# A change to a kernel

A Trainium2 kernel in raw Bass. Each change is traced through the code before it is run; then its result is given, and at the end why.

## The inputs

From the reference program:

~~~python
D_MODEL = 1024
BATCH = 1
SEQ = 256
DEPTH = 1
N_HEADS = 8
HEAD_DIM = 64
ATTN_WIDTH = N_HEADS * HEAD_DIM
ROPE_THETA = 10000.0
MOBA_BLOCK = 256
MOBA_TOPK = 3
Q_CHUNK = 64
SSM_GROUP_SIZE = 16
SSM_GROUPS = 32
SSM_WIDTH = SSM_GROUPS * SSM_GROUP_SIZE
SSM_STATE = 64
DT_MIN = 0.001
DT_MAX = 0.1
IN_WIDTH = SSM_WIDTH + 3 * ATTN_WIDTH + 2 * D_MODEL
N_EXPERTS = 32
TOP_K = 4
D_FF = D_MODEL
SWIGLU_ALPHA = 1.702
SWIGLU_LIMIT = 7.0
MOE_BLOCK = 128
NORM_EPS = 1e-6
NEG_INF = -1e30
DEPTH_2 = 2
NEG_INF_2 = -1e30
TINY = 1e-30
D_FF_2 = 2816
Q_BLOCK = 128
MLA_HEADS = 8
MLA_NOPE = 64
MLA_ROPE = 32
MLA_V = 64
MLA_Q_LORA = 256
MLA_KV_LORA = 128
GLA_HEADS = 4
GLA_DK = 64
GLA_DV = 128
GLA_GATE_RANK = 16
GLA_GATE_TAU = 16.0
GLA_CHUNK = 64
NSA_HEADS = 16
NSA_KV_GROUPS = 4
NSA_HEAD_DIM = 64
NSA_CMP_LEN = 32
NSA_CMP_STRIDE = 16
NSA_CMP_HIDDEN = 128
NSA_SEL_LEN = 64
NSA_TOP_N = 16
NSA_WINDOW = 512
NSA_Q_BLOCK = 64
NSA_FORCE_SCORE = 1e4
HY_IN = sum(HY_SPLITS)
def setup_inputs(seed=0):
    out = dict(first_inputs(seed))
    for name, value in second_inputs(seed + 1).items():
        if name != "x":
            out[name + "_2"] = value
    return out
def setup_inputs(seed=0):
    import zlib
    import numpy as np
    out = dict(_drawn_inputs(seed))
    spreads = {}
    factors = {'ffn_post_g': 3.179,
     'ssm_lam_re': 200.0,
     'b_gate': 8.0,
     'b_up': 8.0,
     'b_down': 8.0,
     'ffn_norm_2': 3.745,
     'mix_norm_2': 3.271,
     'mla_q_norm_2': 8.0,
     'mla_kv_norm_2': 8.0,
     'gla_b_a_2': 3.35,
     'gla_out_norm_2': 7.688,
     'nsa_pos_k_2': 21.42,
     'final_norm_2': 22.846,
     'nsa_pos_v_2': 23.142,
     'ssm_c_re': 4.657}
    for name, (base, spread) in spreads.items():
        noise = np.random.default_rng([zlib.crc32(name.encode()), seed]).standard_normal(out[name].shape)
        drawn = base * np.exp(spread * noise) if base else spread * noise
        out[name] = jnp.asarray(drawn.astype(out[name].dtype))
    for name, factor in factors.items():
        out[name] = (out[name] * factor).astype(out[name].dtype)
    return out
~~~

## The kernel

This version passes the check below. Parts that the changes do not touch are left out, as marked.

~~~python
from contextlib import ExitStack
import numpy as np
import concourse.bass as bass
from concourse import mybir
F32 = mybir.dt.float32
F32R = mybir.dt.float32r
BF16 = mybir.dt.bfloat16
I32 = mybir.dt.int32
ALU = mybir.AluOpType
ACT = mybir.ActivationFunctionType
AX_X = mybir.AxisListType.X
P = 128
S = 256
TT = S // P
D = 1024
# ... lines 16 to 19 left out
E = 32
TOP_K = 4
DFF = 1024
# ... lines 23 to 27 left out
MOE_SLOTS = 64
MOE_STEPS = 2
MOE_COLS = 512
MOE_PIECE = 4096
MOE_PIECES = 6
MOE_RING = 9
FIRST_EXPERT = 0
# ... lines 35 to 49 left out
HEADS, HD = 8, 64
# ... lines 51 to 78 left out
    at, out = 0, {}
# ... lines 80 to 83 left out
PARAM_AT, PARAM_W = offsets(PARAMS)
CONST_AT, CONST_W = offsets(CONSTS)
ANGLE_AT, ANGLE_W = offsets([(n, w) for n, _, _, w in ANGLES])
# ... lines 87 to 116 left out
    def wait(self, at=None):
        self.engine.wait_ge(self.sem, self.n if at is None else at)
# ... lines 119 to 124 left out
        self.src, self.lo, self.width, self.slot, self.at, self.free, self.sem, self.landed = src, lo, width, slot, at, free, sem, landed
class Batch:
    def __init__(self, q, k, v, out, low=None, first=True, last=True, gate=None, cmp=None):
        self.q, self.k, self.v, self.out, self.low, self.first, self.last, self.gate, self.cmp = q, k, v, out, low, first, last, gate, cmp
# ... lines 129 to 132 left out
    plan, order = {}, []
# ... lines 134 to 140 left out
        plan[name] = Item(src, width, slot, freed[slot], landed[slot])
# ... lines 142 to 155 left out
        plan[name] = Part(src, lo, width, slot, 2048 * sub, held[slot, sub], sems[slot, sub], count[slot, sub])
# ... lines 157 to 161 left out
        g, kt = divmod(i, KT)
# ... lines 163 to 181 left out
    before = list(order)
# ... lines 183 to 198 left out
    for at, j in enumerate(NSA_ORDER):
# ... lines 200 to 206 left out
def par(k, name, a=None, b=None):
    lo, hi = PARAM_AT[name]
    return k["params"][:, lo + (a or 0):(lo + b if b is not None else hi)]
def con(k, name, a=None, b=None):
    lo, hi = CONST_AT[name]
    return k["consts"][:, lo + (a or 0):(lo + b if b is not None else hi)]
# ... lines 213 to 224 left out
    k["vs"].mark(dve.tensor_tensor(k["cond"][:, KT:2 * KT], k["cond"][:, 0:KT], k["cond"][:, 2 * KT:3 * KT], ALU.mult))
# ... lines 226 to 236 left out
    it = k["plan"][f"ada{j}"]
    bank = k["ps"][(4, 0, 1)[g]]
    pe.wait_ge(k["landed"][it.slot], it.landed)
    for kk, kt in enumerate(ADA_PARTS[part]):
# ... lines 241 to 246 left out
    g, kt = divmod(i, KT)
    it = k["plan"][f"step{i}"]
# ... lines 249 to 251 left out
        at = it.at + c * 512
        mm = pe.matmul(bank[32 * c:32 * c + 32, :], k["cond"][:, KT + kt:KT + kt + 1].to_broadcast([P, 32]), k["ring"][it.slot][:, at:at + 512], start=kt == 0, stop=kt == KT - 1)
    mm.then_inc(s["ada_ready"], 1)
def ada_vector(k, dve, g):
    s, vs = k["sig"], k["vs"]
    if g == 0:
        it, at = k["plan"]["ada2"], 2 * ADA_GROUP
    else:
        it = k["plan"][f"tail{g}"]
        at = it.at
        dve.wait_ge(it.sem, it.landed)
    r, bank = k["ada_r"][:, g, :], k["ps"][(4, 0, 1)[g]]
    bias, gain = (k["ring"][it.slot][:, at + i * 512:at + (i + 1) * 512] for i in range(2))
    dve.wait_ge(s["ada_ready"], 3 + KT * g)
    vs.mark(dve.tensor_tensor(r, bank, bias, ALU.add))
    vs.wait()
    plus, times = (((64, 128), None), (None, (0, 64)), ((0, 64), (64, 128)))[g]
    if plus:
        lo, hi = plus
        vs.mark(dve.scalar_tensor_tensor(out=r[lo:hi, :], in0=r[lo:hi, :], scalar=1.0, in1=gain[lo:hi, :], op0=ALU.add, op1=ALU.mult))
    if times:
        lo, hi = times
        vs.mark(dve.tensor_tensor(r[lo:hi, :], r[lo:hi, :], gain[lo:hi, :], ALU.mult))
# ... lines 275 to 280 left out
        mm = pe.matmul(k["ps"][6][:, 4 * c:4 * c + 4], k["ada_r"][:, 0, c * P:(c + 1) * P], con(k, "ident")[:, 0:P:32], start=True, stop=True)
# ... lines 282 to 286 left out
def modulation(k, kt):
    at = 4 * (kt % 4) + kt // 4
# ... lines 289 to 295 stand in the diff
    pe.wait_ge(s["ada_rows"], g + 2)
    if i == 1:
        pe.wait_ge(s["wide_read"], 1)
    sel = con(k, "ident")[:, 32 * c:32 * c + 1].to_broadcast([P, P])
    pe.matmul(k["ps"][wide_bank(i)][:, :], sel, k["ada_r"][:, g + 1, :], start=True, stop=True).then_inc(s["wide_ready"], 1)
def ada_wide_scalar(k, act, i):
    s = k["sig"]
    g, c = WIDE_ROWS[i]
    at = (2 + 2 * g) * D + c * 512
    act.wait_ge(s["wide_ready"], i + 1)
    act.activation(k["rows"][:, at:at + 512], k["ps"][wide_bank(i)][:, :], ACT.Copy).then_inc(s["wide_read"], 1)
def angles_vector(k, dve):
    s = k["sig"]
    vs = k["vs"]
# ... lines 310 to 312 left out
    for name, col, freq, w in ANGLES:
        lo, hi = ANGLE_AT[name]
        vs.mark(dve.tensor_scalar(ang[:, lo:hi], con(k, freq), k["posf"][:, col:col + 1], None, ALU.mult))
# ... lines 316 to 325 left out
        vs.mark(dve.scalar_tensor_tensor(out=ang, in0=turns, scalar=-part, in1=ang, op0=ALU.mult, op1=ALU.add))
# ... lines 327 to 341 left out
def norm_stats_scalar(k, act, i):
    s = k["sig"]
    for t in range(TT):
        act.wait_ge(s["x_ready"], 2 * i + t + 1)
        act.activation(k["xn"][:, t, :], k["x"][:, t, :], ACT.Square, accum_out=k["ss"][:, t:t + 1]).then_inc(s["sumsq"], 1)
    act.wait_ge(s["meansq"], i + 1)
    act.activation(k["ss"][:, 2:4], k["ss"][:, 2:4], ACT.Sqrt).then_inc(s["root"], 1)
def stream_at(i):
    return 4 + 4 * (i - 2)
def stream_squares_scalar(k, act, i):
    s = k["sig"]
    for t in range(TT):
        act.wait_ge(s["x_ready"], stream_at(i) + 3 + t)
        act.activation(k["xn"][:, t, :], k["x"][:, t, :], ACT.Square, accum_out=k["ss"][:, t:t + 1]).then_inc(s["sumsq"], 1)
    act.wait_ge(s["meansq"], i + 1)
    act.activation(k["ss"][:, 2:4], k["ss"][:, 2:4], ACT.Sqrt).then_inc(s["root"], 1)
def token_scale_vector(k, dve, i, squared=False):
    s, vs = k["sig"], k["vs"]
    dve.wait_ge(s["sumsq"], 2 * i + 2)
    dve.tensor_scalar(k["ss"][:, 2:4], k["ss"][:, 0:2], 1.0 / D, EPS, ALU.mult, ALU.add).then_inc(s["meansq"], 1)
    dve.wait_ge(s["root"], i + 1)
    if squared:
        vs.mark(dve.reciprocal(k["ss"][:, 4:6], k["ss"][:, 2:4]))
        vs.wait()
        dve.tensor_tensor(k["ss"][:, 6:8], k["ss"][:, 4:6], k["ss"][:, 4:6], ALU.mult).then_inc(s["xn_ready"], 2)
    else:
        dve.reciprocal(k["ss"][:, 4:6], k["ss"][:, 2:4]).then_inc(s["xn_ready"], 2)
# ... lines 369 to 418 left out
def norm_rows_vector(k, dve, i):
    s = k["sig"]
    vs = k["vs"]
    dve.wait_ge(s["sumsq"], 2 * i + 2)
    dve.tensor_scalar(k["ss"][:, 2:4], k["ss"][:, 0:2], 1.0 / D, EPS, ALU.mult, ALU.add).then_inc(s["meansq"], 1)
# ... lines 424 to 426 left out
    for t in range(TT):
        dve.tensor_scalar(k["xn"][:, t, :], k["x"][:, t, :], k["ss"][:, 4 + t:5 + t], None, ALU.mult).then_inc(s["xn_ready"], 1)
# ... lines 429 to 460 left out
    for at, m in enumerate(steps):
        (j, t), kt = divmod(m // kts, 2), m % kts
        it = k["plan"][names[j]]
# ... lines 464 to 475 left out
        mm = pe.matmul(k["ps"][banks[u % len(banks)]][:, 0:n], src[:, kt, t * P:(t + 1) * P], k["ring"][it.slot][:, kt * n:(kt + 1) * n], start=kt == 0, stop=kt == kts - 1)
        if kt == kts - 1:
            mm.then_inc(s["proj_ready"], 1)
def project_read(k, eng, t, base, dsts, part=None, banks=(0, 1, 2, 3), norm=None):
    s = k["sig"]
    for j in part or range(len(dsts)):
# ... lines 482 to 488 left out
        scale = k["ss"][:, 4 + t:5 + t] if norm is not None else 1.0
        if t == 0:
            eng.activation(d, bank, ACT.Copy, scale=scale).then_inc(s["proj_act"], 1)
        elif norm is not None:
            eng.tensor_scalar(d, bank, scale, None, ALU.mult).then_inc(s["proj_dve"], 1)
# ... lines 494 to 502 left out
        self.names, self.ncols, self.base, self.norm, self.at, self.rooms, self.ready = names, ncols, base, norm, at, rooms, ready
# ... lines 504 to 513 left out
    it = k["plan"][e.names[j]]
    act.wait_ge(k["landed"][it.slot], it.landed)
    for sem, at in e.ready(k, j, half):
# ... lines 517 to 533 left out
        kt = 4 * half + kk
        h = [k[part][:, kt, t * P:(t + 1) * P] for part in ("hT_hi", "hT_lo")]
        w = [part(k, e, j, half)[:, kk * n:(kk + 1) * n] for part in (in_high, in_low)]
        mm = split_product(pe, k["ps"][u % 4][:, 0:n], h, w, kt == 0, kt == KT - 1)
# ... lines 538 to 545 left out
        for kt in range(4):
# ... lines 547 to 556 left out
    it = k["plan"]["w_u"]
# ... lines 558 to 560 left out
        for kt in range(KT):
# ... lines 562 to 564 left out
def rope_rotate(eng, steps, dst, src, nh, half, cos, sin, tmp):
# ... lines 566 to 568 left out
    lo, hi = src[:, :, 0:half], src[:, :, half:2 * half]
# ... lines 570 to 577 left out
def angle(k, table, name, p=P):
    lo, hi = ANGLE_AT[name]
    return table[0:p, lo:hi]
def ssm_prep_vector(k, dve):
    s, vs, w = k["sig"], k["vs"], k["ssm_small"]
# ... lines 583 to 606 left out
    s, vs, w = k["sig"], k["vs"], k["ssm_small"]
# ... lines 608 to 644 left out
    vs = k["vs"]
# ... lines 646 to 665 left out
def ssm_turns_scalar(k, act, q):
# ... lines 667 to 671 left out
    act.activation(b, b, ACT.Identity, bias=k["rounds"][:, 1:2]).then_inc(s["trig_turns"], 1)
def ssm_angles(k, dve, q):
    s, vs = k["sig"], k["vs"]
    time = con(k, "time")
# ... lines 676 to 680 left out
        vs.mark(dve.scalar_tensor_tensor(out=a[:, jj, :], in0=time, scalar=ssm_state(k, 6, q * SSM_Q + jj), in1=b[:, jj, :], op0=ALU.mult, op1=ALU.subtract))
    vs.wait()
    for jj in range(SSM_Q):
        vs.mark(dve.scalar_tensor_tensor(out=a[:, jj, :], in0=time, scalar=ssm_state(k, 7, q * SSM_Q + jj), in1=a[:, jj, :], op0=ALU.mult, op1=ALU.add))
# ... lines 685 to 695 left out
def ssm_trig_scalar(k, act, q):
# ... lines 697 to 699 left out
    act.activation(k["table"][:, q, 1, :, :], a, ACT.Sin, scale=TURN).then_inc(s["trig_done"], 1)
    k["acs"].mark(act.activation(b, a, ACT.Abs))
    k["acs"].wait()
    act.activation(k["table"][:, q, 0, :, :], b, ACT.Sin, scale=-TURN, bias=k["quarter"][:, 0:1]).then_inc(s["trig_done"], 1)
# ... lines 704 to 707 left out
    at = 4096 + 1024 * (i % 2)
# ... lines 709 to 712 left out
    s, vs = k["sig"], k["vs"]
# ... lines 714 to 723 left out
    s, vs = k["sig"], k["vs"]
# ... lines 725 to 734 left out
    s, vs = k["sig"], k["vs"]
# ... lines 736 to 765 left out
    lo = PARAM_AT["d_skip"][0]
# ... lines 767 to 770 left out
    it = k["plan"]["ssm_b"]
# ... lines 772 to 797 left out
        j, at = divmod(m, 2 * KT)
        half, t, kt = at // KT, at // 4 % 2, at // KT * 4 + at % 4
        it = k["plan"][f"qkv{2 * j + half}"]
# ... lines 801 to 805 left out
        lo = it.at + (kt % 4) * 512
        mm = pe.matmul(k["ps"][2 + u % 2][:, :], k["hT"][:, kt, t * P:(t + 1) * P], k["ring"][it.slot][:, lo:lo + 512], start=kt == 0, stop=kt == KT - 1)
# ... lines 808 to 825 left out
    it = k["plan"]["w_glu"]
# ... lines 827 to 853 left out
    k["vs"].mark(dve.tensor_tensor(y, y, k["ssm_sig"][:, b, :], ALU.mult))
    k["vs"].wait()
def rows_turn_tensor(k, pe, jobs):
    s = k["sig"]
    pe.wait_ge(s["rows_dve"], 2)
    pe.wait_ge(s["wide_read"], 2)
# ... lines 860 to 867 left out
def turn_read(k, eng, jobs, base, parity):
    s = k["sig"]
    for j, (dst, n, cols, *gain) in enumerate(jobs):
# ... lines 871 to 875 left out
        if parity == 0:
            eng.activation(dst, src, ACT.Copy, scale=gain[0] if gain else 1.0).then_inc(s["heads_T_act"], 1)
# ... lines 878 to 884 left out
        mm = pe.transpose(k["ps"][bank][0:n, col:col + p], src, con(k, "ident")[0:p, 0:p])
    mm.then_inc(k["sig"]["heads_T"], 1)
def turned_copy(k, eng, scalar, job, bank, ready):
# ... lines 888 to 891 left out
    if scalar:
        eng.activation(dst, src, ACT.Copy, scale=gain[0] if gain else 1.0).then_inc(s["heads_T_act"], 1)
# ... lines 894 to 911 left out
def attend_tensor(k, pe, batches, out_free=None, between=None, after=None, fill=None, single=False):
    s = k["sig"]
    fill = fill or {}
    mask, ident = k["mask_b"][:, 0, :], k["mask_b"][:, 1, :]
    def masks(u, banks):
        ends = [[banks[side][:, lo + keys - P:lo + keys] for side in range(2)] for lo, keys in ((0, P), (P, S))]
        if u.q(0, 0).shape[0] == HD:
            for end in ends:
                for half in range(2):
                    for side in range(2):
                        rows = slice(HD * side, HD * (side + 1))
# ... lines 923 to 932 left out
        for lo, keys, t in ((0, P, 0), (P, S, 1)):
# ... lines 934 to 976 left out
        if after is not None and n in after:
# ... lines 978 to 982 left out
    s, vs = k["sig"], k["vs"]
# ... lines 984 to 1013 left out
        if fill is not None and n in fill:
# ... lines 1015 to 1025 left out
def attend_scalar(k, act, batches, ending=None, single=False):
# ... lines 1027 to 1040 left out
    def out(u):
        act.wait_ge(s["o_ready"], u.pair + 1)
        act.activation(u.out, out_bank(k, u, single)[:, 0:S], ACT.Copy).then_inc(s["o_copied"], 1)
# ... lines 1044 to 1074 left out
        g, at = h // (NSA_H // NSA_G), 3 * h
# ... lines 1076 to 1092 left out
    lo = merge_columns(p)
    return k["ring"][k["plan"][merge_item(p)].slot][:, lo:lo + 2048]
def merge_low(k, p):
    slot, lo = k["plan"][merge_item(p)].slot, merge_columns(p)
# ... lines 1097 to 1104 left out
        it = k["plan"][f"merge0_{p}"]
        act.wait_ge(it.sem, it.landed)
    else:
        it = k["plan"][merge_item(p)]
# ... lines 1109 to 1118 left out
def rows_split_high(k, act, name, rows):
    act.activation(k[name + "_hi"][:, :, :], rows, ACT.Copy).then_inc(k["sig"]["in_w_hi"], 1)
def rows_split_low(k, dve, name, rows):
    s = k["sig"]
    dve.wait_ge(s["in_w_hi"], MERGE_AT[name])
    low_part(dve, k[name + "_lo"][:, :, :], rows, k[name + "_hi"][:, :, :]).then_inc(s["in_w_lo"], 1)
# ... lines 1125 to 1135 left out
def merge_part_tensor(k, pe, p):
    s = k["sig"]
    i, r = divmod(p, 3)
    rows = "m" if r < 2 else ("ys", "ya")[i % 2]
# ... lines 1140 to 1146 left out
    merge_split_ready(k, pe, "hT" if r < 2 else rows)
    merge_split_ready(k, pe, p)
    hi, lo = merge_high(k, p), merge_low(k, p)
    for kk in range(4):
        kt = 4 * (r % 2) + kk if r < 2 else kk
        w = [part[:, kk * 512:(kk + 1) * 512] for part in (hi, lo)]
        for t in range(TT):
# ... lines 1154 to 1157 left out
            h = [k[f"{rows}_{part}"][:, kt, t * P:(t + 1) * P] for part in ("hi", "lo")]
            mm = split_product(pe, k["ps"][merge_bank(i, r // 2, t)][:, :], h, w, kt == 0, kk == 3 and r > 0)
    mm.then_inc(s["merge_ready"], 1)
def first_gate_tensor(k, pe, p, rows, low):
    s = k["sig"]
    pe.wait_ge(s["in_w_hi"], MERGE_AT[p])
    if rows == "m_lo":
        pe.wait_ge(s["in_w_lo"], MERGE_AT["hT"])
# ... lines 1166 to 1172 stand in the diff
def first_gate_fill(k, pe):
    def lows():
        for p in range(2):
            first_gate_tensor(k, pe, p, "m_lo", False)
    return {
        ("turn", 0): lambda: first_gate_tensor(k, pe, 0, "m_hi", False),
        ("score", 3): lambda: first_gate_tensor(k, pe, 1, "m_hi", False),
        ("turn", 3): lows,
        "weigh": lambda: first_gate_tensor(k, pe, 0, "m_hi", True)}
def merge_turn_tensor(k, pe, c):
    s = k["sig"]
    pe.wait_ge(s["merged"], 4 * c + 4)
    for b in range(2):
        for kk in range(2):
            for t in range(TT):
                lo = (4 * c + 2 * b + kk) * P
                mm = pe.transpose(k["ps"][b][:, (2 * kk + t) * P:(2 * kk + t + 1) * P], k["xn"][:, t, lo:lo + P], con(k, "ident"))
# ... lines 1190 to 1213 left out
    s, vs = k["sig"], k["vs"]
# ... lines 1215 to 1226 left out
def mix_out_tensor(k, pe, half, t, c):
# ... lines 1228 to 1235 left out
    hi, lo = merge_high(k, f"out{2 * half + c}"), merge_low(k, f"out{2 * half + c}")
# ... lines 1237 to 1239 left out
        mm = split_product(pe, k["ps"][4 + 2 * half + t][:, :], h, w, c == 0 and kk == 0, c == 1 and kk == 3)
# ... lines 1241 to 1305 left out
        self.names, self.at, self.kts, self.base = names, at, kts, base
# ... lines 1307 to 1312 left out
def out_high(k, c, half, kt, n=1):
# ... lines 1314 to 1319 left out
def out_plain(k, c, half, kt, n=1):
    return k["ring"][k["plan"][c.names[half]].slot][:, kt * 512:(kt + n) * 512]
def out_low(k, c, half, kt, n=1):
# ... lines 1323 to 1326 left out
        it = k["plan"][name]
# ... lines 1328 to 1338 left out
    for kt in kts:
# ... lines 1340 to 1365 left out
def post_norm_scalar(k, act, sem, sem_at, src, done, base):
# ... lines 1367 to 1374 left out
    act.activation(k["ss"][:, 2:4], k["ss"][:, 2:4], ACT.Sqrt).then_inc(s["post_root"], 1)
def post_norm_vector(k, dve, src, done, base, row):
    s, vs = k["sig"], k["vs"]
# ... lines 1378 to 1381 left out
        vs.mark(dve.tensor_tensor(k["xn"][:, t, half * 512:(half + 1) * 512], src(half, t), g, ALU.mult))
# ... lines 1383 to 1385 left out
    vs.mark(dve.tensor_tensor(k["ss"][:, 0:2], k["ss4"][:, :, 0], k["ss4"][:, :, 1], ALU.add))
    vs.wait()
    dve.tensor_scalar(k["ss"][:, 2:4], k["ss"][:, 0:2], 1.0 / D, EPS, ALU.mult, ALU.add).then_inc(s["post_mean"], 1)
    gained(3)
    dve.wait_ge(s["post_root"], base + 1)
    vs.mark(dve.reciprocal(k["ss"][:, 4:6], k["ss"][:, 2:4]))
    vs.wait()
    for t in range(TT):
        dve.scalar_tensor_tensor(out=k["x"][:, t, :], in0=k["xn"][:, t, :], scalar=k["ss"][:, 4 + t:5 + t], in1=k["x"][:, t, :], op0=ALU.mult, op1=ALU.add).then_inc(s["x_ready"], 1)
def moe_norm_scalar(k, act):
# ... lines 1396 to 1402 left out
    act.activation(k["ss"][:, 2:4], k["ss"][:, 2:4], ACT.Sqrt).then_inc(s["post_root"], 1)
def moe_norm_vector(k, dve):
    s, vs = k["sig"], k["vs"]
    def cols(half):
        return slice(half * 512, (half + 1) * 512)
    def gained(t, half):
        dve.wait_ge(s["moe_done"], 2 * t + half + 1)
# ... lines 1410 to 1415 stand in the diff
    vs.mark(dve.tensor_tensor(k["ss"][:, 0:2], k["ss4"][:, :, 0], k["ss4"][:, :, 1], ALU.add))
    vs.wait()
    dve.tensor_scalar(k["ss"][:, 2:4], k["ss"][:, 0:2], 1.0 / D, EPS, ALU.mult, ALU.add).then_inc(s["post_mean"], 1)
    gained(0, 1)
    dve.wait_ge(s["post_root"], 2)
    vs.mark(dve.reciprocal(k["ss"][:, 4:6], k["ss"][:, 2:4]))
# ... lines 1422 to 1428 left out
class Unit:
    def __init__(self, n, p, at, width):
        self.n, self.p, self.at, self.width, self.light = n, p, at, width, width == 32
        self.first = self.last = None
class Event:
    def __init__(self, v, unit, i):
        self.v, self.unit, self.i = v, unit, i
        self.gate_parts = ((0, 2), (1, 3)) if unit.light else ((2 * i,), (2 * i + 1,))
        self.down_parts = (4, 5) if unit.light else (4 + i,)
        self.turn_at = self.down_at = v + 1
        self.begins, self.ends = i == 0, unit.light or i == 1
# ... lines 1440 to 1442 left out
        self.units, self.events = units, events
        self.slots = range(events[0].v, events[-1].v + 3)
        self.at = {e.v: e for e in events}
# ... lines 1446 to 1461 left out
def moe_plan():
    units, events, plan = [], [], []
# ... lines 1464 to 1481 left out
MOE_PLAN = moe_plan()
# ... lines 1483 to 1486 left out
def moe_stream():
    out, last = [], {}
    for a, plan in enumerate(MOE_PLAN):
# ... lines 1490 to 1497 left out
    first = [piece for piece in out if piece[:2] == (0, 0)]
# ... lines 1499 to 1525 left out
def router_gain(k, kt):
    at = 16 + 4 * (kt % 4) + kt // 4
    return k["fcol"][:, at:at + 1]
def router_shift(k, kt):
    at = 2 + 4 * (kt % 4) + kt // 4
    return k["fcol"][:, at:at + 1]
# ... lines 1532 to 1537 left out
    lo = PARAM_AT["router_w"][0]
    act.wait_ge(s["gcol_done"], 2)
    for kt in range(KT):
        ins = act.activation(k["wr"][:, kt * E:(kt + 1) * E], k["params"][:, lo + kt * E:lo + (kt + 1) * E], ACT.Copy, scale=router_gain(k, kt))
# ... lines 1542 to 1544 left out
    lo = PARAM_AT["router_w"][0]
    for kt in range(KT):
        mm = pe.matmul(k["ps"][3][:, 0:E], router_shift(k, kt).to_broadcast([P, P]), k["params"][:, lo + kt * E:lo + (kt + 1) * E], start=kt == 0, stop=kt == KT - 1)
    mm.then_inc(s["gcol_ready"], 1)
def router_stats_scalar(k, act):
    s = k["sig"]
    for t in range(TT):
        act.wait_ge(s["x_ready"], 2 + t + 1)
        act.activation(k["xn"][:, t, :], k["x"][:, t, :], ACT.Square, accum_out=k["ss"][:, t:t + 1]).then_inc(s["sumsq"], 1)
# ... lines 1554 to 1558 left out
    act.activation(k["ss"][:, 2:4], k["ss"][:, 2:4], ACT.Sqrt).then_inc(s["root"], 1)
    turned_copy(1)
def router_stats_vector(k, dve):
    s, vs = k["sig"], k["vs"]
# ... lines 1563 to 1572 left out
    dve.tensor_scalar(k["ss"][:, 2:4], k["ss"][:, 0:2], 1.0 / D, EPS, ALU.mult, ALU.add).then_inc(s["meansq"], 1)
    turned_copy(1)
    dve.wait_ge(s["root"], 2)
# ... lines 1576 to 1587 stand in the diff
        pe.wait_ge(s["x_ready"], 2 + t + 1)
        if t == 1:
# ... lines 1590 to 1599 left out
        for kt in range(KT):
            c = kt % 4
            mm = pe.matmul(k["ps"][4 + t][32 * c:32 * c + 32, 0:P], k["wr"][:, kt * E:(kt + 1) * E], k["hT"][:, kt, t * P:(t + 1) * P], start=kt < 4, stop=kt >= 4)
        mm.then_inc(s["router_pe"], 1)
    for t in range(TT):
# ... lines 1605 to 1610 stand in the diff
        pe.matmul(bank[:, 2 * E:3 * E], k["one_row"][:, :], k["chosen"][:, t, :], start=t == 0, stop=t == TT - 1)
    for t in range(TT):
# ... lines 1613 to 1619 left out
    pe.wait_ge(s["router_dve"], ROUTER_DVE["keys_ready"])
    pe.matmul(k["ps"][7][0:1, E:2 * E], con(k, "expert")[0:E, :], k["perm"][0:E, :], start=True, stop=True)
# ... lines 1622 to 1627 stand in the diff
            mm = pe.transpose(k["ps"][3][0:E, (2 * kind + t) * P:(2 * kind + t + 1) * P], rows[:, t, :], con(k, "ident"))
    mm.then_inc(s["router_pe"], 1)
def sort_sums_tensor(k, pe):
    s = k["sig"]
    pe.wait_ge(s["router_dve"], ROUTER_DVE["weights_T_done"])
    for kind in range(2):
        for t in range(TT):
            mm = pe.matmul(k["ps"][2][:, (2 * kind + t) * E:(2 * kind + t + 1) * E], k["wT"][0:E, kind, t * P:(t + 1) * P], k["perm"][0:E, :], start=True, stop=True)
    mm.then_inc(s["router_pe"], 1)
# ... lines 1637 to 1643 left out
def router_vector(k, dve):
    s, vs = k["sig"], k["vs"]
# ... lines 1646 to 1649 left out
    for t in range(TT):
        vs.mark(dve.scalar_tensor_tensor(out=lg[:, t, :], in0=k["ps"][6][:, t * E:(t + 1) * E], scalar=k["ss"][:, 4 + t:5 + t], in1=k["router_c"][:, :], op0=ALU.mult, op1=ALU.add))
    vs.wait()
    for t in range(TT):
        vs.mark(dve.max(out=k["top8"][:, t, :], in_=lg[:, t, :]))
# ... lines 1655 to 1665 left out
    vs.mark(dve.scalar_tensor_tensor(out=k["level"][:, :, :], in0=cum, scalar=TOP_K + 0.5, in1=k["level"][:, :, :], op0=ALU.is_lt, op1=ALU.mult))
# ... lines 1667 to 1679 left out
    dve.tensor_scalar(k["perm"][0:w, :], con(k, "pos_rank")[0:w, :], k["counts"][0:w, 2:3], None, ALU.is_equal).then_inc(s["router_dve"], 1)
    vs.mark(dve.tensor_scalar(k["perm_b"][0:w, :], con(k, "pos_rank")[0:w, :], k["counts"][0:w, 2:3], None, ALU.is_equal))
    dve.wait_ge(s["router_pe"], ROUTER_PE["places_ready 2"])
    for t in range(TT):
        vs.mark(dve.scalar_tensor_tensor(out=k["place"][:, t, :], in0=k["ps"][5][:, t * E:(t + 1) * E], scalar=1.0, in1=k["chosen"][:, t, :], op0=ALU.add, op1=ALU.mult))
    dve.wait_ge(s["router_pe"], ROUTER_PE["order_sum"])
# ... lines 1686 to 1693 stand in the diff
    vs.wait()
# ... lines 1695 to 1711 left out
def bias_split_vector(k, dve):
    s, vs = k["sig"], k["vs"]
    lo, hi = slice(E, 2 * E), slice(2 * E, 3 * E)
    dve.wait_ge(s["bias_loaded"], 48)
    b, r, parts = k["b_gu"], k["b_rest"], k["b_parts"]
# ... lines 1717 to 1725 left out
    dve.tensor_copy(parts[hi, :], r[hi, :]).then_inc(s["moe_bias"], 1)
# ... lines 1727 to 1736 left out
def router_scalar(k, act):
    s = k["sig"]
    act.wait_ge(s["router_dve"], ROUTER_DVE["router_in"])
    for t in range(TT):
        act.activation(k["wexp"][:, t, :], k["logits"][:, t, :], ACT.Exp, bias=k["stat"][:, 0, 2 + t:3 + t]).then_inc(s["router_exp"], 1)
# ... lines 1742 to 1785 left out
def sweeps_sync(k, sp):
# ... lines 1787 to 1789 left out
    with sp.If(flag > 0):
        for a in range(1, MOE_SWEEPS):
            moe_sync(k, sp, a)
        sp.wait_ge(s["moe_gu"], MOE_PLAN[-1].events[-1].v + 1)
        sp.wait_ge(s["moe_down"], MOE_PLAN[-1].events[-1].v + 1)
# ... lines 1795 to 1813 stand in the diff
    s = k["sig"]
    plan = MOE_PLAN[sweep]
    def gate_up(e, between):
        v, u = e.v, e.unit
        q, n = u.n // 2, u.width
        bank = k["ps"][v % 2]
        at = u.n % 2 * MOE_SLOTS
        x = k["xeT"][:, q % 2, :, at:at + n]
        tiles = [(i, h) for i in ((0, 1) if u.light else (e.i,)) for h in range(2)]
        pe.wait_ge(s["moe_xe_read"], gather_of(u) + 1)
        if v >= 2:
            pe.wait_ge(s["moe_hid_read"], v - 1)
        for kh in range(2):
            w = {j // 2: moe_piece(k, pe, sweep, u.p, j) for j in e.gate_parts[kh]}
# ... lines 1828 to 1836 left out
        if v == 0:
            pe.wait_ge(s["moe_bias"], 1)
# ... lines 1839 to 1841 left out
        mm.then_inc(s["moe_gu"], 1)
# ... lines 1843 to 1880 left out
    def bring_back(u, t):
# ... lines 1882 to 1886 left out
        if base == 4:
            pe.wait_ge(s["moe_xe_read"], gather_of(u) + 1)
# ... lines 1889 to 1894 left out
    if sweep > 0:
        pe.wait_ge(s["moe_added"], 2 * plan.units[0].n)
        gather_tensor(k, pe, gather_of(plan.units[0]))
# ... lines 1898 to 1905 stand in the diff
            for e in plan.turned(w):
# ... lines 1907 to 1916 left out
            bring_back(u, 1)
# ... lines 1918 to 1927 stand in the diff
            turn(e)
# ... lines 1929 to 1946 left out
def moe_flush_vector(k, dve, sweep, done):
    s = k["sig"]
    plan = MOE_PLAN[sweep]
    for w in plan.slots:
        if w not in plan.at:
            for u in plan.brought(w):
                for t in range(TT):
                    moe_add_vector(k, dve, plan, u, t, done if u is plan.units[-1] else s["moe_added"])
def moe_vector(k, dve, sweep, part="whole"):
    s, ms = k["sig"], k["ms"]
    plan = MOE_PLAN[sweep]
# ... lines 1958 to 1964 stand in the diff
                lo = u.n % 2 * MOE_SLOTS
                for t in range(TT):
                    ins = dve.tensor_scalar(k["ones"][:, t, lo:lo + MOE_SLOTS], con(k, "time", u.at, u.at + MOE_SLOTS), k["sorted"][:, 0, t, u.p:u.p + 1], k["ss"][:, 4 + t:5 + t], ALU.is_equal, ALU.mult)
        ins.then_inc(s["moe_ones"], 1)
    def weigh_tokens(u):
# ... lines 1970 to 1972 left out
        for t in range(TT):
            ins = dve.tensor_scalar(k["share"][:, t, :].rearrange("p (a b) -> p a b", a=times), slots(u.at, u.width, times), k["sorted"][:, 0, t, u.p:u.p + 1], k["sorted"][:, 1, t, u.p:u.p + 1], ALU.is_equal, ALU.mult)
        ins.then_inc(s["moe_weighed"], 1)
    def swiglu(e):
# ... lines 1977 to 1980 left out
        dve.wait_ge(s["moe_gu"], v + 1)
# ... lines 1982 to 1990 left out
        dve.tensor_tensor(k["moe_h"][:, v % 2, :], k["moe_up"][:, :], k["moe_sg"][:, :], ALU.mult).then_inc(s["moe_act"], 1)
# ... lines 1992 to 2002 stand in the diff
        if e is None:
            continue
# ... lines 2005 to 2035 stand in the diff
        act.wait_ge(s["moe_hid"], v + 1)
# ... lines 2037 to 2039 left out
    def sigmoid(e):
# ... lines 2041 to 2044 left out
        act.activation(k["moe_sg"][:, :], k["moe_gate"][:, :], ACT.Sigmoid, scale=ALPHA).then_inc(s["moe_sig"], 1)
# ... lines 2046 to 2057 left out
    if part != "tail":
        gathered(gather_of(plan.units[0]))
    for w in moe_slots(sweep, part):
        for e in plan.turned(w):
            turned(e)
        if w in plan.at:
            sigmoid(plan.at[w])
            if w == MOE_SECOND:
                bias_scalar(k, act)
            if ends and plan.at[w] is plan.events[-1]:
# ... lines 2068 to 2077 stand in the diff
def moe_ahead(k, sp, n):
    a, p, j = MOE_STREAM[n]
    sp.dma_start(k["pieces"][n][:, :], k["src"]["moe"][MOE_PIECES * FIRST_EXPERT + j, :, :]).then_inc(k["moe_landed"][n], 16)
def moe_sync(k, sp, sweep):
    s = k["sig"]
    e = {}
    for n in range(len(MOE_AHEAD), len(MOE_STREAM)):
        a, p, j = MOE_STREAM[n]
        if a != sweep:
# ... lines 2087 to 2093 left out
        elif n > MOE_RING:
            old = MOE_STREAM[n - MOE_RING]
            sp.wait_ge(s["moe_gu"] if old[2] < 4 else s["moe_down"], MOE_LAST[old] + 1)
# ... lines 2097 to 2099 left out
        if n == MOE_TAIL[0]:
            old = MOE_STREAM[MOE_TAIL[1] - MOE_RING]
            sp.wait_ge(s["moe_gu"] if old[2] < 4 else s["moe_down"], MOE_LAST[old] + 1)
# ... lines 2103 to 2314 left out
def final_scalar(k, act):
    s = k["sig"]
    for t in range(TT):
# ... lines 2318 to 2323 left out
        act.activation(k["ss"][:, 2 + t:3 + t], k["ss"][:, 2 + t:3 + t], ACT.Sqrt).then_inc(s["root"], 1)
def final_vector(k, dve):
# ... lines 2326 to 2332 left out
    def mean(t):
# ... lines 2334 to 2336 left out
        dve.tensor_scalar(k["ss"][:, 2 + t:3 + t], k["ss"][:, t:t + 1], 1.0 / D, EPS, ALU.mult, ALU.add).then_inc(s["meansq"], 1)
    def finish(t):
# ... lines 2339 to 2341 left out
        dve.tensor_scalar(k["xn"][:, t, :], k["xn"][:, t, :], k["ss"][:, 4 + t:5 + t], None, ALU.mult).then_inc(s["xn_ready"], 1)
# ... lines 2343 to 2601 left out
def gla_soft_scalar(k, act):
    s = k["sig"]
    act.wait_ge(s["gla_abs"], 1)
    act.activation(k["gla"][:, :, :], k["gla"][:, :, :], ACT.Exp, scale=-1.0).then_inc(s["gla_soft"], 1)
    act.wait_ge(s["gla_soft"], 1)
    act.activation(k["gla"][:, :, :], k["gla"][:, :, :], ACT.Ln, bias=1.0).then_inc(s["gla_soft"], 1)
def gla_exp_scalar(k, act):
# ... lines 2609 to 2611 left out
    act.activation(k["ge"][:, 1, :, :], k["gd"][:, :, :], ACT.Exp, scale=-1.0).then_inc(s["gla_exp"], 1)
    act.activation(k["ge"][:, 2, :, :], k["gb"][:, :, :], ACT.Exp).then_inc(s["gla_exp"], 1)
    act.activation(k["gdec"][:, :, :], k["gb"][:, :, CHUNK - 1:S:CHUNK], ACT.Exp).then_inc(s["gla_exp"], 1)
def gla_silu_scalar(k, act, t):
# ... lines 2616 to 2618 left out
    act.activation(k["rsig"][:, t, :], k["ps"][gla_silu_bank(t)][:, :], ACT.Sigmoid, scale=k["ss"][:, 4 + t:5 + t]).then_inc(s["gla_silu"], 1)
# ... lines 2620 to 2658 left out
def gla_turned_vector(k, dve):
    s = k["sig"]
    for b in range(2):
        dve.wait_ge(s["heads_T_act"], HY_HALF + 7 + b + 1)
        hi, lo = gla_turn_jobs(k)[1][b]
        low_part(dve, lo, k["ps"][b][:, :], hi).then_inc(s["heads_T_dve"], 1)
# ... lines 2665 to 2677 left out
def nsa_key_rows(k, eng, steps, t, w, done, tmp):
    cos, sin = angle(k, k["cos"], f"b{t}"), angle(k, k["sin"], f"b{t}")
    kd = k["kd"][:, t, w, :, :, :]
    rows = (k["nkv"], k["nwv"])[w]
# ... lines 2682 to 2850 left out
def program(nc, src, out):
    ctx = ExitStack()
    with ctx:
# ... lines 2854 to 2863 left out
        def place(stack, name, shape, dt=F32):
            t = stack.enter_context(nc.sbuf_tensor(name, shape, dt))
            k[name] = t
            return t
# ... lines 2868 to 2981 left out
        first = dict(k)
# ... lines 2983 to 2990 stand in the diff
        k["b_down"] = k["xeT"][:, 1, :, :].rearrange("p a b -> p (a b)")
# ... lines 2992 to 3085 left out
        moba, mla, nsa = moba_batches(f), mla_batches(second), nsa_batches(third)
        qk_jobs = [[(k["xn"][:, t, (2 * b + c) * P:(2 * b + c + 1) * P], P, (2 * c + t) * P) for c in range(2) for t in range(TT)] for b in range(4)]
# ... lines 3088 to 3091 left out
        def _(sp):
# ... lines 3093 to 3108 left out
            sp.wait_ge(s["merge_ready"], 12)
            for j in range(3):
# ... lines 3111 to 3120 stand in the diff
            sp.dma_start(f["b_down"][0:E, :], src["b_down"]).then_inc(s["bias_loaded"], 16)
            sweeps_sync(f, sp)
            stream(after)
            sp.wait_ge(s["out_ready"], 12)
            sp.dma_start(k["final_row"][:, :], src["final_norm"]).then_inc(s["late_loaded"], 16)
            for t in range(TT):
                sp.wait_ge(k["sig"]["xn_ready"], 2 * 8 + t + 1)
                sp.dma_start(out.rearrange("o (t p) d -> p (o t) d", p=P)[:, t, :], k["xn"][:, t, :]).then_inc(k["sig"]["stored"], 16)
            sp.wait_ge(k["sig"]["stored"], 16 * TT)
        @block.scalar
        def _(act):
# ... lines 3132 to 3159 left out
            for i in range(2):
                ada_wide_scalar(f, act, i)
# ... lines 3162 to 3164 left out
            act.activation(f["m_hi"][:, :, :], k["hT"][:, :, :], ACT.Copy).then_inc(s["in_w_hi"], 1)
            glu_scalar(f, act)
# ... lines 3167 to 3180 stand in the diff
            ffn_weights_high(k, act, 0, 0, 0)
            ffn_scalar(k, act, 0, gain["ffn", 0], lambda: in_weights_high(second, act, HY_IN, 0, 0))
# ... lines 3183 to 3247 left out
        def _(dve):
# ... lines 3249 to 3276 left out
            for t in range(TT):
                dve.wait_ge(*((s["proj_act"], 3) if t == 0 else (s["proj_dve"], 3)))
                rope_rotate(dve, k["vs"], k["xn"][:, t, :].rearrange("p (h x) -> p h x", h=16), f["qk"][:, t, :].rearrange("p (h x) -> p h x", h=16), 16, 32,
# ... lines 3280 to 3283 left out
            ssm_gate_vector(f, dve, 1)
# ... lines 3285 to 3290 stand in the diff
            sort_vector(f, dve)
# ... lines 3292 to 3387 left out
        def _(pe):
# ... lines 3389 to 3397 left out
            pe.wait_ge(s["hT_dve"], 2)
# ... lines 3399 to 3413 stand in the diff
            in_first_tensor(second, pe, HY_IN)
# ... lines 3415 to 3461 left out
            attend_tensor(second, pe, mla, (s["gla_out"], 2), last_heads, fill={("score", 2): last_turned},
                          after={2: lambda: gla_turn_tensor(second, pe), 3: first_products})
# ... lines 3464 to 3536 left out
def expert_pieces(gate, up, down_):
# ... lines 3538 to 3540 left out
    rows = down_.reshape(n, MOE_STEPS, 4, P, D).transpose(0, 1, 3, 2, 4).reshape(n, MOE_STEPS, P, MOE_PIECE)
# ... lines 3542 to 3579 left out
def layout(a):
# ... lines 3581 to 3614 left out
    rows = lambda v: np.repeat(v.reshape(4, 512), 32, axis=0)
# ... lines 3616 to 3654 left out
def kernel(**inputs):
# ... lines 3656 to 3659 left out
    src = {n: nc.dram_tensor(f"in_{n}", v.shape, mybir.dt.from_np(v.dtype), kind="ExternalInput").ap() for n, v in arrays.items()}
# ... lines 3661 to 3664 left out
~~~

## The check

Each version is built for the chip and then run in the instruction-level simulator with its race detector on. The run must end, and the outputs must be finite and agree with the reference within bounds. A version can fail by a data race, a semaphore race, a deadlock, NaN or inf, wrong values, a read of memory that it has not written, or a refusal by the build. The simulator fills memory that was never written with NaN and refuses most reads of bytes that still belong to an earlier tile.

## Change 1, to the kernel above

~~~diff
--- before.py
+++ after.py
@@ -289,7 +289,7 @@
     return k["gcol"][:, at + 2:at + 3], k["gcol"][:, at:at + 1]
 WIDE_ROWS = ((0, 0), (0, 1), (1, 2), (1, 3))
 def wide_bank(i):
-    return (0, 0, 6, 7)[i]
+    return (0, 0, 0, 1)[i]
 def ada_wide_tensor(k, pe, i):
     s = k["sig"]
     g, c = WIDE_ROWS[i]
@@ -1166,7 +1166,7 @@
     if low:
         pe.wait_ge(s["in_w_lo"], MERGE_AT[p])
     if p == 0 and rows == "m_hi" and not low:
-        pe.wait_ge(s["wide_read"], 4)
+        pe.wait_ge(s["wide_read"], 2)
     w = merge_low(k, p) if low else merge_high(k, p)
     for kk in range(4):
         pe.matmul(k["ps"][merge_bank(0, 0, 0)][:, :], k[rows][:, 4 * p + kk, 0:P], w[:, kk * 512:(kk + 1) * 512], start=p == 0 and rows == "m_hi" and not low and kk == 0, stop=False)
@@ -1410,6 +1410,7 @@
         vs.mark(dve.tensor_tensor(k["xn"][:, t, cols(half)], k["total"][:, t, cols(half)], k["rows"][:, 5 * D + half * 512:5 * D + (half + 1) * 512], ALU.mult))
     def added(t, half):
         dve.scalar_tensor_tensor(out=k["x"][:, t, cols(half)], in0=k["xn"][:, t, cols(half)], scalar=k["ss"][:, 4 + t:5 + t], in1=k["x"][:, t, cols(half)], op0=ALU.mult, op1=ALU.add).then_inc(s["x_ready"], 1)
+    dve.wait_ge(s["wide_read"], 4)
     gained(0, 0)
     gained(1, 0)
     dve.wait_ge(s["post_square"], 8)
@@ -1576,12 +1577,6 @@
     vs.mark(dve.reciprocal(k["ss"][:, 4:6], k["ss"][:, 2:4]))
     folded(0)
     folded(1)
-def first_slots_vector(k, dve):
-    u = MOE_PLAN[0].units[0]
-    for t in range(TT):
-        ins = dve.tensor_scalar(k["ones"][:, t, 0:MOE_SLOTS], con(k, "time", u.at, u.at + MOE_SLOTS), k["place"][:, t, FIRST_EXPERT:FIRST_EXPERT + 1],
-                                k["ss"][:, 4 + t:5 + t], ALU.is_equal, ALU.mult)
-    ins.then_inc(k["sig"]["moe_ones"], 1)
 def router_tensor(k, pe):
     s = k["sig"]
     for t in range(TT):
@@ -1605,6 +1600,8 @@
         pe.wait_ge(s["router_dve"], ROUTER_DVE[f"folded_read {t}"])
         mm = pe.matmul(k["ps"][6][:, t * E:(t + 1) * E], k["lgT"][:, t * P:(t + 1) * P], con(k, "fold"), start=True, stop=True)
     mm.then_inc(s["router_pe"], 1)
+    for i in (2, 3):
+        ada_wide_tensor(k, pe, i)
     pe.wait_ge(s["router_dve"], ROUTER_DVE["chosen"])
     bank = k["ps"][6]
     for t in range(TT):
@@ -1622,6 +1619,7 @@
     pe.matmul(k["ps"][7][0:1, 2 * E:3 * E], k["counts"][0:E, 0:1], k["perm"][0:E, :], start=True, stop=True).then_inc(s["router_pe"], 1)
 def sort_tensor(k, pe):
     s = k["sig"]
+    pe.wait_ge(s["wide_read"], 4)
     pe.wait_ge(s["router_dve"], ROUTER_DVE["weights_ready"])
     for kind, rows in enumerate((k["place"], k["wtok"])):
         for t in range(TT):
@@ -1686,8 +1684,6 @@
     dve.tensor_copy(k["order"][0:1, :], k["ps"][7][0:1, E:2 * E]).then_inc(s["router_dve"], 1)
     vs.wait()
     vs.mark(dve.tensor_scalar(k["place"][:, :, :], k["place"][:, :, :], 1.0, None, ALU.subtract))
-    vs.wait()
-    first_slots_vector(k, dve)
     dve.wait_ge(s["router_exp"], 2)
     dve.wait_ge(s["router_dve"], ROUTER_DVE["chosen"])
     vs.mark(dve.tensor_tensor(k["wtok"][:, :, :], k["chosen"][:, :, :], k["wexp"][:, :, :], ALU.mult))
@@ -1795,19 +1791,16 @@
 def moe_back(plan, u, t):
     return 4 if t == 1 and u in plan.units[-2:] else 6
 def gather_of(u):
-    return u.n if u.n < 2 else u.n // 2 + 1
-def gather_columns(g):
-    return (g * MOE_SLOTS, (g + 1) * MOE_SLOTS) if g < 2 else (0, P)
+    return u.n // 2
 def gather_tensor(k, pe, g):
     s = k["sig"]
-    lo, hi = gather_columns(g)
     pe.wait_ge(s["moe_ones"], g + 1)
     if g >= 1:
         pe.wait_ge(s["moe_xe_read"], g)
     for kt in range(KT):
         for t in range(TT):
             at = kt % 4 * P
-            mm = pe.matmul(k["ps"][4 + kt // 4][:, at + lo:at + hi], k["x"][:, t, kt * P:(kt + 1) * P], k["ones"][:, t, lo:hi], start=t == 0, stop=t == TT - 1)
+            mm = pe.matmul(k["ps"][4 + kt // 4][:, at:at + P], k["x"][:, t, kt * P:(kt + 1) * P], k["ones"][:, t, :], start=t == 0, stop=t == TT - 1)
         if kt % 4 == 3:
             mm.then_inc(s["moe_xe"], 1)
 def moe_tensor(k, pe, sweep, part="whole"):
@@ -1898,8 +1891,6 @@
     for w in moe_slots(sweep, part):
         back = plan.brought(w)
         def first_half():
-            if (sweep, w) == (0, 0):
-                sort_sums_tensor(k, pe)
             for u in back:
                 bring_back(u, 0)
         if w == MOE_SECOND:
@@ -1918,10 +1909,8 @@
         if w == MOE_SECOND:
             bias_tensor(k, pe)
             pe.wait_ge(s["y_kept"], 4)
-        if (sweep, w) == (0, 0):
-            gather_tensor(k, pe, 1)
         if plan.gathers(w):
-            gather_tensor(k, pe, plan.at[w].unit.n // 2 + 2)
+            gather_tensor(k, pe, plan.at[w].unit.n // 2 + 1)
         for e in plan.downs(w) if w != MOE_SECOND else ():
             down(e)
         for e in plan.turned(w, late=True):
@@ -1958,7 +1947,7 @@
     def slots(at, n, times):
         return con(k, "time", at, at + n).unsqueeze(1).to_broadcast([P, times, n])
     def place_tokens(g):
-        if g >= 2:
+        if g >= 1:
             dve.wait_ge(s["moe_xe"], 2 * g)
         for u in plan.units:
             if gather_of(u) == g:
@@ -1992,11 +1981,9 @@
     if part != "tail":
         if sweep == 0:
             dve.wait_ge(s["router_dve"], ROUTER_DVE["sorted_done"])
-            place_tokens(1)
-        else:
-            g0 = gather_of(plan.units[0])
-            place_tokens(g0)
-            place_tokens(g0 + 1)
+        g0 = gather_of(plan.units[0])
+        place_tokens(g0)
+        place_tokens(g0 + 1)
     for w in moe_slots(sweep, part):
         back = plan.brought(w)
         e = plan.at.get(w)
@@ -2005,31 +1992,27 @@
         for u in back:
             moe_add_vector(k, dve, plan, u, 0, s["moe_added"])
         swiglu(e)
-        if (sweep, w) == (0, 0):
-            place_tokens(2)
         if w == MOE_SECOND:
             bias_vector(k, dve)
-            place_tokens(3)
+            place_tokens(2)
         for u in back:
             moe_add_vector(k, dve, plan, u, 1, s["moe_added"])
         if e.ends:
             weigh_tokens(e.unit)
             if e.unit.n % 2 == 0 and 0 < e.unit.n <= plan.units[-1].n - 4:
-                place_tokens(e.unit.n // 2 + 3)
+                place_tokens(e.unit.n // 2 + 2)
 def moe_scalar(k, act, sweep, part="whole", ends=False):
     s = k["sig"]
     plan = MOE_PLAN[sweep]
     units = {u.n: u for each in MOE_PLAN for u in each.units}
     def gathered(g):
-        q = max(g - 1, 0)
-        lo, hi = gather_columns(g)
-        if q >= 2:
-            act.wait_ge(s["moe_gu"], units[2 * (q - 1)].first)
+        if g >= 2:
+            act.wait_ge(s["moe_gu"], units[2 * (g - 1)].first)
         for kt in range(KT):
             if kt % 4 == 0:
                 act.wait_ge(s["moe_xe"], 2 * g + kt // 4 + 1)
             at = kt % 4 * P
-            ins = act.activation(k["xeT"][:, q % 2, kt, lo:hi], k["ps"][4 + kt // 4][:, at + lo:at + hi], ACT.Identity, scale=router_gain(k, kt), bias=router_shift(k, kt))
+            ins = act.activation(k["xeT"][:, g % 2, kt, :], k["ps"][4 + kt // 4][:, at:at + P], ACT.Identity, scale=router_gain(k, kt), bias=router_shift(k, kt))
         ins.then_inc(s["moe_xe_read"], 1)
     def turned(e):
         v = e.v
@@ -2068,10 +2051,8 @@
                 sqrt_table_scalar(k, act)
         for e in plan.turned(w, late=True):
             turned(e)
-        if (sweep, w) == (0, 0):
-            gathered(1)
         if plan.gathers(w):
-            gathered(plan.at[w].unit.n // 2 + 2)
+            gathered(plan.at[w].unit.n // 2 + 1)
         for u in plan.shared(w):
             results(u)
             shares(u)
@@ -2983,8 +2964,8 @@
         moe = ExitStack()
         over_mix = [place(moe, "piece0", [P, MOE_PIECE])]
         a = ExitStack()
-        place(a, "b_gu", [P, 2 * DFF])
-        place(a, "b_rest", [P, 2 * DFF])
+        k["b_gu"] = first["rows"][:, 3 * D:5 * D]
+        k["b_rest"] = k["xn"][:, :, :].rearrange("p a b -> p (a b)")
         a.close()
         over_mix += [place(moe, f"piece{i}", [P, MOE_PIECE]) for i in (1, 2)]
         place(moe, "xeT", [P, 2, KT, 2 * MOE_SLOTS])
@@ -3111,10 +3092,9 @@
                 sp.dma_start(f["b_gu"][j * E:(j + 1) * E, :], src["b_gu"]).then_inc(s["bias_loaded"], 16)
             moe_ahead(f, sp, 3)
             moe_ahead(f, sp, 0)
+            moe_ahead(f, sp, 1)
             sp.wait_ge(s["out_ready"], 2)
             moe_ahead(f, sp, 5)
-            sp.wait_ge(s["moe_bias"], 1)
-            moe_ahead(f, sp, 1)
             sp.wait_ge(s["out_ready"], 4)
             moe_ahead(f, sp, 2)
             moe_ahead(f, sp, 4)
@@ -3167,14 +3147,14 @@
             turn_read(f, act, qk_reads, 0, 0)
             act.wait_ge(s["rows_dve"], 2)
             merge_split_high(f, act, 1)
-            for i in (2, 3):
-                ada_wide_scalar(f, act, i)
             attend_scalar(f, act, moba, single=True)
             merge_scalar(f, act)
             sqrt_table_scalar(f, act)
             router_weights_scalar(f, act)
             post_norm_scalar(f, act, s["out_ready"], (1, 2, 3, 4), mix_bank, s["post_square"], 0)
             router_stats_scalar(f, act)
+            for i in (2, 3):
+                ada_wide_scalar(f, act, i)
             router_scalar(f, act)
             sweeps_scalar(f, act)
             moe_norm_scalar(f, act)
@@ -3285,6 +3265,7 @@
             attend_vector(f, dve, moba, fill={1: lambda: stream_split_low(f, dve), 2: lambda: merge_split_low(f, dve, 0)})
             merge_vector(f, dve)
             bias_split_vector(f, dve)
+            dve.wait_ge(s["moe_bias"], 1)
             post_norm_vector(f, dve, mix_bank, s["post_square"], 0, 2)
             router_stats_vector(f, dve)
             router_vector(f, dve)
@@ -3399,15 +3380,14 @@
             u_tensor(f, pe, 0)
             ssm_tensor(f, pe)
             rows_turn_tensor(f, pe, qk_jobs)
-            for i in (2, 3):
-                ada_wide_tensor(f, pe, i)
             turned(k, pe, 4)
-            attend_tensor(f, pe, moba, (s["wide_read"], 4), fill=first_gate_fill(f, pe), single=True)
+            attend_tensor(f, pe, moba, (s["wide_read"], 2), fill=first_gate_fill(f, pe), single=True)
             merge_tensor(f, pe)
             router_const_tensor(f, pe)
             router_tensor(f, pe)
+            sort_tensor(f, pe)
+            sort_sums_tensor(f, pe)
             gather_tensor(f, pe, 0)
-            sort_tensor(f, pe)
             sweeps(f, pe, moe_tensor)
             stream_turn_tensor(k, pe, 2, 0)
             ffn_tensor(k, pe, 0, nxt=3)
~~~

### Trace

1. Diff, in order.
 - `wide_bank`: broadcasts 2 and 3 move from banks 6, 7 to 0, 1. `first_gate_tensor` waits for `wide_read` 2, not 4.
 - `moe_norm_vector` gains a wait on `wide_read` 4. `first_slots_vector` goes, with its call and one `vs.wait()`.
 - `router_tensor` issues broadcasts 2 and 3 after the fold. `sort_tensor` waits for `wide_read` 4.
 - Gathers are renumbered `u.n // 2`, each 128 columns wide in `ones`, banks 4 and 5, and `xeT`. Semaphores are `moe_ones`, `moe_xe`, `moe_xe_read`.
 - `b_gu` becomes `rows[:, 3D:5D]` and `b_rest` becomes `xn`. Piece 1 is loaded earlier.
 - ScalarE runs broadcasts 2 and 3 after the router statistics. VectorE waits for `moe_bias` before `post_norm_vector`.
 - PE order becomes router, sort, sort sums, gather 0. `attend_tensor` takes `(wide_read, 2)`.

2. Do `wide_ready` and `wide_read` still pair up? PE issues i = 0, 1, 2, 3 once each, and ScalarE waits for i+1 and increments `wide_read`. On ScalarE, 2 and 3 stand after `router_stats_scalar` and before `router_scalar`. PE reaches them after `folded_read`, which VectorE gives inside or after its statistics. Neither needs `router_exp`. The count reaches 4 before `sort_tensor`, so no cycle appears here.

3. Who owns banks 0 and 1 at the new place? `merge_turn_tensor` transposed into them earlier, and the mix output consumes what was copied out. The router's transposes of `x` are in left-out lines. Whatever bank they use, the logit matmuls read `hT`, which is copied out of those transposes, and the fold follows the logits. The router's visible results are in 3 to 7. After the broadcasts, `gate_up` writes `k["ps"][v % 2]`, and PE has passed `pe.wait_ge(s["wide_read"], 4)` in `sort_tensor`. That closes reuse of both banks.

4. Does relaxing 4 to 2 expose banks 6 or 7 in attention? The old broadcasts wrote them right after `rows_turn_tensor`, with only `ada_rows` as a wait for i = 2 and 3. Their earlier readers therefore had to be finished for PE at that point. The new attention starts no earlier in PE order, and nobody reads a broadcast from 6 or 7 now. Closed by that old issue position.

5. Which `rows` columns are written? i = 0 and 1 give 2D and 2D+512. i = 2 gives (2+2)·D + 1024 = 5D, and i = 3 gives 5D+512. The visible reader of 5D:6D is `moe_norm_vector`, now behind `wide_read` 4. `b_gu` at 3D:5D is 2048 columns, the width of `2 * DFF`, disjoint from 2D:3D and 5D:6D. Any other user of 3D:5D would be in left-out lines.

6. The broadcasts now read `ada_r[:, 2, :]` after the mix. Is it still intact? `ada_rows` covers the write. Where `ada_r` lies relative to the pieces loaded after `merge_ready` 12 is left out, so this stays an open risk and not a finding.

7. Is `xn` free for `b_rest`? It holds the merged rows, which PE transposes in `merge_turn_tensor`. `bias_split_vector` follows `merge_vector`, and the low parts of the turned rows come from VectorE there, judging by its place; the exact wait is left out. Afterwards the last reader of `r`, `dve.tensor_copy(parts[hi, :], r[hi, :])`, increments `moe_bias`. The new `dve.wait_ge(s["moe_bias"], 1)` precedes the `xn` write of `post_norm_vector`. The Trainium skill's VectorE page says the drain alone does not make a same-engine read-after-write safe; the pair here is a write after a read, and this wait orders it. ScalarE's `xn` squares in `router_stats_scalar` wait for `x_ready`, later still.

8. Piece 1 is 4096 fp32, 16 KiB. The old `b_gu` and `b_rest` were 8 KiB each at that start, so they covered exactly piece 1. They no longer live there, so dropping the `moe_bias` wait is consistent. The lower half was already written by DMA after `merge_ready` 12. The upper half was first written by VectorE after `merge_vector`; now DMA writes it after `merge_ready` 12. It cannot hold mix operands that PE reads up to `out_ready` 4 unless `bias_split_vector` had some wait on them, and none is printed. A merge scratch there that is still in use after `merge_ready` 12 would race, but the layout is left out. Open risk.

9. Does the removed `vs.wait()` leave `place` unfinished? Its subtract is marked, `wtok` reads only `chosen` and `wexp`, and the following `vs.wait()` covers both marks. `sort_tensor` reads `place` after `weights_ready`. `router_dve` loses no increment, since `first_slots_vector` raised only `moe_ones`.

10. PE reorder: sort increments `router_pe`, then sort sums, the same relative order as before. Sort sums wait for `weights_T_done`, which VectorE gives in `sort_vector` without any gather. Gather 0 then waits for `moe_ones` 1, given after `sorted_done`. No cycle.

11. Gather trips.
 - VectorE: `place_tokens(0)` writes units 0 and 1 at columns 0 and 64, so all 128 are written, and `moe_ones` = 1. `place_tokens(1)` waits for `moe_xe` 2, which gather 0 reaches.
 - PE: gather 0 writes banks 4 and 5. Gather 1 in slot `MOE_SECOND` is `1 // 2 + 1`, and waits for `moe_ones` 2 and `moe_xe_read` 1.
 - At `MOE_SECOND`, `place_tokens(2)` waits for `moe_xe` 4, after gather 1.
 - Middle: unit 2 ending gives `place_tokens(3)`, waiting for 6, so gathers 0 to 2; gather 2 is issued at unit 2. It matches.
 - Last: the bound n ≤ last−4 places units n+4 and n+5, pair n//2+2, the last existing pair.
 - Later sweeps start at g0 with a wait of 2·g0, all earlier gathers.

12. ScalarE: `gathered(g)` writes `xeT[:, g % 2]`, and gate-up reads `q % 2` with q = `u.n // 2`. For g = 2 it waits for `moe_gu` ≥ first event of unit 2, so units 0 and 1 have been consumed. `gate_up` waits for `gather_of(u) + 1`: 1 for units 0 and 1, 2 for units 2 and 3. `bring_back` into bank 4 uses the same count, hence after the last gather is read.

13. Banks 4 and 5 before gather 0: VectorE's read of bank 5 for `place` precedes the `moe_ones` increment in its own chain of waited marks. Each gather matmul writes 128 columns inside one bank and closes each start/stop pair before the next, so a cleared written-bit of a finished region loses nothing. The PSUM page's flag rule is kept.

14. Weighing: counts, banks and waits agree, and each move has its wait (`wide_read` 4 twice, `moe_bias` once). The riskiest new access is `b_rest` in `xn`, closed on its far side by `dve.wait_ge(s["moe_bias"], 1)`. What remains rests on left-out layout: the late read of `ada_r`, the earlier load of piece 1 and other users of `rows[:, 3D:5D]`. If one failed, it would be a data race. The forecast is a pass.

Verdict before the run: it passes the check (chance of passing: 77 in 100).

### Result

The version failed with a semaphore race.

~~~text
SemaphoreRace: SP (I-142) increments semaphore 171:bias_loaded from 48 to 64 and is not ordered after DVE (I-13001)'s wait for it >= 48, which can be met by SP (I-131) (incremented it to 16), SP (I-132) (incremented it to 32), SP (I-133) (incremented it to 48) and also by SP (I-132) (incremented it to 32), SP (I-133) (incremented it to 48) and this update: on hardware the wait may pass after either.
~~~

## Trying a fix

The three `b_gu` loads on SP, I-131 to I-133, raise `bias_loaded` to 16, 32 and 48. DVE's I-13001 is the wait for 48 in `bias_split_vector`. SP's I-142 is the `b_down` load, which raises it to 64. DMAs from one queue finish in no fixed order, so I-142's 16 can stand in for I-131's, and DVE may read rows of `b_gu` that have not landed. The change set this off by dropping `sp.wait_ge(s["moe_bias"], 1)`: DVE raises `moe_bias` after its wait, so that line had also ordered the later `b_down` load. Step 8 judged it only as cover for piece 1. One repair is to order I-142 after DVE's wait. Immediately before the `b_down` load, the wait does so while piece 1 stays early.

~~~diff
--- before.py
+++ after.py
@@ -3099,4 +3099,5 @@
             moe_ahead(f, sp, 2)
             moe_ahead(f, sp, 4)
+            sp.wait_ge(s["moe_bias"], 1)
             sp.dma_start(f["b_down"][0:E, :], src["b_down"]).then_inc(s["bias_loaded"], 16)
             sweeps_sync(f, sp)
~~~

SP now issues the `b_down` load only after `bias_split_vector` has passed its wait for 48 and raised `moe_bias`, so the increment to 64 cannot be counted early. The split needs the `b_gu` loads and earlier vector work, all issued before this point, so no cycle is expected. The wait adds no count or space. The main risk is a hidden second fault: piece 1's early load or the new homes of `b_gu` and `b_rest` rest on left-out layout. Chance of passing: 74 in 100.

The patched version passed the check.

The run confirms that waiting for `moe_bias` before `b_down` removes the reported race, and no second fault appeared, so the risk named in the forecast did not show; the patched version was not run on a chip. The patch cures the fault. It gives up issuing `b_down`, and what SP issues after it, before the bias split ends; piece 1 stays early. An SP wait for `bias_loaded` 48 at the same place would also supply the order.

## Why change 1 failed

For a wait for at least a count, an increment that it did not count is safe when ordered after the wait, or after the increments that the wait counted. The `b_down` load had neither order. Before the change the SP wait on `moe_bias` gave the first; what remained ahead of `b_down`, the waits for `out_ready` 2 and 4, are PE counts that the checker does not find ordered after the vector wait.

The Trainium skill's DMA page supports the rule for a chip: DMAs sharing a semaphore can fill each other's counts, and completion is not FIFO. A chip could then split a bias not fully landed, though this needs increments from `b_down` to arrive before the last ones of a much earlier load; that was not run.

The trace in hindsight. Step 8 went wrong where it called "dropping the `moe_bias` wait" consistent. The step never followed SP's queue onward to the `b_down` load, printed shortly after, nor set its increment beside `dve.wait_ge(s["bias_loaded"], 48)`. Step 1 recorded only that piece 1 is loaded earlier and did not list the deleted SP wait, and step 14 declared that each move has its wait.

The new wait on `moe_bias` that step 7 rightly credits for `xn` is on VectorE and does not hold back SP's `b_down` load.

Step 14 also said that what remained rested on left-out layout and would fail as a data race, but the fault was a semaphore race between printed lines. The patched version keeps the same early piece 1, `b_rest` in `xn` and late `ada_r` read, and the simulator reported nothing for them.

To carry over. When a change deletes a wait from a DMA-issuing queue, list every later increment on that queue. Where one raises a semaphore on which another engine waits for a smaller count, check that it is still ordered after that wait or after the increments that the wait counts.
